# A change to a kernel

A Trainium2 kernel in Tile. Each change is traced through the code before it is run; then its result is given, and at the end why.

## The inputs

From the reference program:

~~~python
D_MODEL = 1024
BATCH = 1
SEQ = 256
DEPTH = 2
N_MIXERS = 2
N_POOL_LAYERS = (DEPTH + 1) // 2
N_MOBA_LAYERS = DEPTH // 2
POOL_WINDOWS = (2, 4, 8, 16)
N_POOL_GROUPS = len(POOL_WINDOWS)
POOL_GROUP = D_MODEL // N_POOL_GROUPS
HEAD_DIM = 64
N_HEADS = D_MODEL // HEAD_DIM
MOBA_BLOCK = 256
MOBA_TOPK = 3
Q_CHUNK = 128
NUM_BUCKETS = 32
MAX_DISTANCE = 1024
D_FF = 4 * D_MODEL
EPS = 1e-6
DEPTH_2 = 1
N_META = 16
GDN_HEADS = D_MODEL // 256
GDN_DK = 128
GDN_DV = 128
FOX_HEADS = D_MODEL // 128
FOX_DH = 64
D_MIX = GDN_HEADS * GDN_DV + FOX_HEADS * FOX_DH
CONV_K = 4
CHUNK = 64
BLOCK_Q = 128
D_FF_2 = -(-8 * D_MODEL // (3 * 256)) * 256
MASK_VALUE = -1e30
GDN_QKV = 2 * GDN_HEADS * GDN_DK + GDN_HEADS * GDN_DV
IN_SIZES = (GDN_HEADS * GDN_DK, GDN_HEADS * GDN_DK, GDN_HEADS * GDN_DV, GDN_HEADS * GDN_DV,
            GDN_HEADS, GDN_HEADS,
            FOX_HEADS * FOX_DH, FOX_HEADS * FOX_DH, FOX_HEADS * FOX_DH, FOX_HEADS)
D_IN = sum(IN_SIZES)
def setup_inputs(seed=0):
    out = dict(first_inputs(seed))
    for name, value in second_inputs(seed + 1).items():
        if name != "x":
            out[name + "_2"] = value
    return out
def setup_inputs(seed=0):
    import zlib
    import numpy as np
    out = dict(_drawn_inputs(seed))
    spreads = {}
    factors = {'norm_mix': 6.763,
     'norm_mlp': 3.533,
     'pool_scale': 3.283,
     'attn_norm_w_2': 3.532,
     'gdn_norm_w_2': 22.208,
     'ffn_norm_w_2': 12.621,
     'final_norm_w_2': 23.117,
     'fgate_b_2': 2.99}
    for name, (base, spread) in spreads.items():
        noise = np.random.default_rng([zlib.crc32(name.encode()), seed]).standard_normal(out[name].shape)
        drawn = base * np.exp(spread * noise) if base else spread * noise
        out[name] = __import__('jax').numpy.asarray(drawn.astype(out[name].dtype))
    for name, factor in factors.items():
        out[name] = (out[name] * factor).astype(out[name].dtype)
    return out
~~~

## The kernel

This version passes the check below. Parts that the changes do not touch are left out, as marked.

~~~python
import numpy as np
import concourse.bacc as bacc
import concourse.bass as bass
import concourse.tile as tile
from concourse import mybir
from concourse.bass_utils import run_bass_kernel_spmd
F32 = mybir.dt.float32
F32R = mybir.dt.float32r
I32 = mybir.dt.int32
AF = mybir.ActivationFunctionType
ALU = mybir.AluOpType
P = 128
D = 1024
KT = D // P
S = 256
NMETA = 16
T2 = NMETA + S
# ... lines 18 to 23 left out
GH = 4
# ... lines 25 to 29 left out
B_FIRST = 4 * 128
# ... lines 31 to 40 left out
C_FEAT = 0.6
T2K = 8
R_LEFT = 10
# ... lines 44 to 51 stand in the diff
F_INV = 6
R_INV = 1.6
S_AT, T_AT, V_AT = 1, 2, 3
# ... lines 55 to 63 left out
def shape_constants():
# ... lines 65 to 78 left out
    for g, w in enumerate(POOL_WINDOWS):
# ... lines 80 to 83 left out
        first = near / cnt[None, :] - own
        bd[:, B_FIRST + g * P:B_FIRST + (g + 1) * P] = first
        pooled1[0, g * S:g * S + P] = first.sum(0)
# ... lines 87 to 94 left out
    return np.eye(P, dtype=np.float32), bd, mk, onehot, pooled1
V_NMIX0, V_NMLP0, V_NMIX1, V_NMLP1, V_ATT, V_FFN, V_C = 0, 1, 2, 3, 4, 5, 6
V_B = 7
V_BG, V_POOL = 15, 16
def interleave(main, filler, ratio=None):
    owed = 0.0
    for r in main:
        owed += r if ratio is None else ratio
        while owed >= 1.0:
            owed -= 1.0
            next(filler, None)
    for _ in filler:
        pass
def filled(main, filler):
    owed = 0.0
    for r in main:
        owed += r
        while owed > 0:
            owed -= next(filler, owed)
    for _ in filler:
        pass
def costing(gen, cost):
    for _ in gen:
        yield cost
FIRST_STEPS = """
s101:mraw s001:mraw bn win2:acc s100:raw s000:raw wp:raw wph1 g2:split s00m0:acc ident s110:split s00m1
s10m0:acc g3 wpl1 win0:acc s11m0:mm s10m1 s00r win1:mm s010:split wph0 s00t s011:raw gate3 s111:mraw s10r g0:raw
gate2 s00c s01m0:tp phf1 phf2 wpl0 s10t phf0 s210:split s10c pst0 win3:tp pst1 phi1 plo1 phi0 s01m1 s11m1 pst2
s01r plo0 s211:mraw phf3 s11r pst3 phi3 g1 wu10 s01t s01c s300:split plo3 phi2 phf4 s11t s11c phf5 plo2 gate0
pst4 phf6 phf7 pst6 prod0:acc pst5 phi6 phi4 phi5 prod1:acc pst7 plo6 phi7 s21m0:acc plo4 s21m1 s21r po0 plo5
s301:split s21t tok0:mm:tp po3 po2 prod2:mm gate1 plo7 s21c po1 wuh10 tok1 prod3:acc sh0:raw tok2 tok3 po4 sh1
wul10 po5 tok4:tp:acc po6 tok5 add00 po7 s310:mraw add10 sq00 tok6 wu00 tok7 s30m0:acc add01 s30m1 add11 sq11
sq10 sq01 y1 col0 y2 s30r xn0v s30t s311:split wuh11 xn1v feat0:acc xn0a s30c feat1 feat2:mm feat3 col1 xn1a
mhf0 mhi0 s31m0:mm mhf1 mhi1 wuh00 sh2:mraw sh3 mlo0 up10 feat4:tp mlo1 wul11 up11 wul00 wuh01 s31m1 up00 feat5
wul01 col2 sh4:split s31r col3 mhf2 mhi2 s31t mlo2 s31c up01 mhf3 mhi3 up12 wu11 col4 mhf4 mlo3 mhi4 mlo4
feat6:tp sh5 up02 wu01 wuh12 wuh13 sh6:split col5 mhf5 wul12 feat7 mhi5 wul13 wuh02 mlo5 sh7 wul02 wuh03 up13
col6 up03 up14 mhf6 up15 col7 mhi6 mlo6 wul03 up04 mhf7 up05 wu21 up16 up06 mhi7 mlo7 up07 up17 wu20
"""
def build(tc, a, out):
    nc = tc.nc
    vec, act, pe, pool, sp = nc.vector, nc.scalar, nc.tensor, nc.gpsimd, nc.sync
    from contextlib import ExitStack
    ctx = ExitStack()
    with ctx:
        const = ctx.enter_context(tc.tile_pool(name="const", bufs=1))
# ... lines 140 to 142 left out
        work = ctx.enter_context(tc.tile_pool(name="work", bufs=2))
# ... lines 144 to 147 left out
        def acc_tile(name):
            return pacc.tile([P, 512], F32, tag="acc", name=name)
        def mm_tile(name):
            return pmm.tile([P, 512], F32, tag="mm", name=name)
# ... lines 152 to 163 left out
        def set_fences():
            fences[:] = [last_on(e) for e in (mybir.EngineType.DVE, mybir.EngineType.Activation)]
        def later():
            st = ExitStack()
            for f in fences:
                st.enter_context(tc.issue_after(f))
            return st
        class Chunk:
            def __init__(self, src, name, raw=None, spare=0, inmraw=0):
# ... lines 173 to 175 left out
                if raw is not None:
                    sp.dma_start(raw[2], src)
                    self.raw[0] = raw[2]
            def piece(self, i):
                if i not in self.pieces:
                    self.piece_hi(i)
                    self.piece_lo(i)
                return self.pieces[i]
            def load(self, c0):
                if c0 not in self.raw:
                    n = min(2048, self.src.shape[1] - c0)
                    self.raw[c0] = raw_piece(self.src[:, c0:c0 + n], f"{self.name}_r{c0}")
            def piece_hi(self, i):
                c0 = i // 2 * 2048
                self.load(c0)
                r = self.raw[c0][:, i % 2 * PIECE:(i % 2 + 1) * PIECE]
                if i < self.spare or i < self.inmraw:
                    if i < self.inmraw:
                        both = p1.tile([P, 2048], F32R, tag="mraw", name=f"{self.name}_m{i}", bufs=2)
                    else:
                        both = big_tile(f"{self.name}_p{i}", F32R)
                    hi, lo = both[:, :PIECE], both[:, PIECE:2 * PIECE]
                else:
                    hi = wsp.tile([P, PIECE], F32R, tag="whi", name=f"{self.name}_h{i}")
                    lo = wsp.tile([P, PIECE], F32R, tag="wlo", name=f"{self.name}_l{i}")
                self.pieces[i] = (hi, lo)
                with later():
                    act.activation(hi, r, AF.Copy)
            def piece_lo(self, i):
                hi, lo = self.pieces[i]
                r = self.raw[i // 2 * 2048][:, i % 2 * PIECE:(i % 2 + 1) * PIECE]
                with later():
                    vec.tensor_tensor(lo, r, hi.bitcast(F32), ALU.subtract)
# ... lines 209 to 212 left out
        def split_chunk(src, name, spare=0):
            return Chunk(src, name, spare=spare)
        def mm3(ps, l, r, first, last):
            pe.matmul(ps, l[0], r[0], start=first, stop=False)
# ... lines 217 to 228 left out
        def vcol(v):
            return vecs[:, v * KT:(v + 1) * KT]
        class InOrder:
            def __init__(self, pe):
                self.pe, self.last = pe, None
            def go(self, f, a, k):
                with ExitStack() as st:
                    if self.last is not None:
# ... lines 237 to 245 left out
        def rsqrt_guess(v, n, name, rows=P, scale=1.0):
            y = work.tile([P, n], F32, tag=f"rs_y{n}", name=f"{name}_y", bufs=4)[:rows]
            h = work.tile([P, n], F32, tag=f"rs_h{n}", name=f"{name}_h", bufs=2)[:rows]
            t = work.tile([P, n], F32, tag=f"rs_t{n}", name=f"{name}_t", bufs=2)[:rows]
            pool.tensor_tensor(y, v, halves_of[:rows, :n], ALU.pow)
            vec.tensor_scalar(h, v, -0.5 * scale, None, ALU.mult)
            return y, h, t
        def rsqrt_step(y, h, t, n, scale=1.0):
            if n == 1:
                vec.scalar_tensor_tensor(t, y, y, h, ALU.mult, ALU.mult)
            else:
                vec.tensor_tensor(t, y, y, ALU.mult)
# ... lines 258 to 266 stand in the diff
            t = work.tile([P, n], F32, tag=f"rs_t{n}", name=f"{name}_t", bufs=2)[:rows]
            vec.tensor_scalar(y.bitcast(I32), v.bitcast(I32), -0.5, RSQRT_MAGIC, ALU.mult, ALU.add)
            vec.tensor_scalar(h, v, -0.5, None, ALU.mult)
            for _ in range(3):
                y = rsqrt_step(y, h, t, n)
            return y
        def square_sum(src, ss, n, name, rows=P):
            sq = work.tile([P, 512], F32, tag="sq", name=f"{name}_sq{n}", bufs=1)
# ... lines 275 to 284 stand in the diff
            for n in range(2):
                c = slice(n * 512, (n + 1) * 512)
                vec.tensor_scalar(xn[:, c], xs[:, c], y, None, ALU.mult)
            return xn
        def sums_of(xs, name, rows=P):
            ss = ss_tile(name)
            for n in range(2):
                square_sum(xs[:, n * 512:(n + 1) * 512], ss, n, name, rows)
            return ss
        def transposed_h(xn, scale, shift, hi, lo, c0, name, rows=P):
            for g in range(2):
                tp = tp_tile(f"{name}_tp{g}")
                for k in range(4):
                    kt = 4 * g + k
                    pe.transpose(tp[:, k * P:k * P + rows], xn[:, kt * P:(kt + 1) * P], ident[:rows, :rows])
                modulated_group(tp, scale, shift, hi, lo, c0, g, name, rows)
        def pair_scaled(tp, scale, shift, kt, name, rows=P, eng=act):
            hf = work.tile([P, T2 + 4], F32, tag="prob", name=f"{name}_hf{kt}", bufs=4)[:, :T2]
            hf = hf[:, :2 * P].rearrange("p (k n) -> p k n", k=2)[:, :, :rows]
            for k in range(2):
                o, src = hf[:, k], tp[:, (kt + k) % 4 * P:(kt + k) % 4 * P + rows]
                col = slice(kt + k, kt + k + 1)
                if eng is vec:
                    vec.tensor_scalar(o, src, scale[:, col], shift[:, col], ALU.mult, ALU.add)
                elif shift is None:
                    act.activation(o, src, AF.Copy, scale=scale[:, col])
                else:
                    act.activation(o, src, AF.Identity, bias=shift[:, col], scale=scale[:, col])
            return hf
        def pair_split(hf, hi, lo, c0, kt, rows=P):
            ks = slice(kt, kt + 2)
            h_ap = hi[:, ks, c0:c0 + rows]
            vec.tensor_copy(h_ap, hf)
            vec.tensor_tensor(lo[:, ks, c0:c0 + rows], hf, h_ap.bitcast(F32), ALU.subtract)
        def modulated_group(tp, scale, shift, hi, lo, c0, g, name, rows=P):
            for kt in (4 * g, 4 * g + 2):
                pair_split(pair_scaled(tp, scale, shift, kt, name, rows), hi, lo, c0, kt, rows)
        def hl_tiles(name, n):
            hi = big_tile(f"{name}_hi", F32R)[:, :KT * n].rearrange("p (k n) -> p k n", k=KT)
            lo = big_tile(f"{name}_lo", F32R)[:, :KT * n].rearrange("p (k n) -> p k n", k=KT)
            return hi, lo
        p1ctx = ExitStack()
        ctx.callback(p1ctx.close)
        p1 = p1ctx.enter_context(tc.tile_pool(name="p1", bufs=1))
# ... lines 329 to 334 left out
        act.activation(cact, vcol(V_C), AF.Silu)
        act.activation(c32[:, :, 0], vcol(V_C), AF.Silu)
        modcol = [const.tile([P, 4 * KT], F32, name=f"modcol{i}") for i in range(2)]
        gates = {}
        COL_OF = {0: 0, 1: 1, 3: 2, 4: 3}
        def gate_tile(i, j):
            if (i, j) not in gates:
                gates[i, j] = p1.tile([P, D], F32, tag="gate", name=f"gate{i}{j}", bufs=2)
            return gates[i, j]
# ... lines 344 to 349 left out
        def column(i, s, kt, w):
            dst = column_of(i, s, kt)
            vec.tensor_tensor_reduce(out=w, in0=w, in1=crow, scale=1.0, scalar=bias_of(i, s, kt), op0=ALU.mult,
# ... lines 353 to 365 left out
        def gate_units(i, j):
            units = []
            for hf in range(2):
                st = {}
                def unit(q, hf=hf, st=st):
# ... lines 371 to 373 left out
                    if q == 0:
                        st["ac"] = t2k(f"macc{i}{j}{hf}")
                    ac = st["ac"]
                    for k in range(4):
                        kt = 4 * q + k
                        w = r[:, k * 512:(k + 1) * 512]
                        if kt == 0:
                            vec.tensor_scalar(ac, w, cact[:, kt:kt + 1], None, ALU.mult)
                        else:
                            vec.scalar_tensor_tensor(ac, w, cact[:, kt:kt + 1], ac, ALU.mult, ALU.add)
                    if q == 0:
                        return
                    def sums(ac=ac):
                        tp = tp_tile(f"mps{i}{j}{hf}")
                        pe.matmul(tp, ones, ac, start=True, stop=True)
# ... lines 389 to 391 left out
                    if delay[0]:
                        sums_due.append(sums)
# ... lines 394 to 399 left out
        def add_to_x(ps, tok, n, gate, ss, name):
            xs = x[:, tok, n * 512:(n + 1) * 512]
            if callable(gate):
                gate = gate()
            if gate is None:
                vec.tensor_tensor(xs, ps, xs, ALU.add)
            else:
                tmp = t2k(f"{name}_t")
                vec.tensor_tensor(tmp, ps, gate[:, n * 512:(n + 1) * 512], ALU.mult)
                vec.tensor_tensor(xs, tmp, xs, ALU.add)
# ... lines 410 to 417 stand in the diff
                if final is not None:
                    src = [big_tile(f"{name}_q{t}")[:, :D] for t in range(2)]
                xn = [big_tile(f"{name}_xn{t}")[:, :D] for t in range(2)]
                tps = [None, None]
                ys = {}
                def add(t, n):
                    c = slice(n * 512, (n + 1) * 512)
                    add_to_x(ac[t, n], t, n, gate, None, f"{name}{t}{n}")
                    if final is not None:
                        vec.tensor_tensor(src[t][:, c], x[:, t, c], final[:, c], ALU.mult)
                def squares(t, n):
                    c = slice(n * 512, (n + 1) * 512)
# ... lines 430 to 436 stand in the diff
                        r = work.tile([P, 1], F32, tag="ssv", name=f"{name}r{t}", bufs=4)
                        vec.tensor_scalar(v[:, 0:1], ss[t][:, 0:1], ss[t][:, 1:2], D * EPS, ALU.add, ALU.add)
# ... lines 439 to 449 stand in the diff
                    for kt in range(KT):
                        pe.transpose(tps[t][kt // 4][:, kt % 4 * P:(kt % 4 + 1) * P], xn[t][:, kt * P:(kt + 1) * P], ident)
                def scaled(t, kt):
                    return pair_scaled(tps[t][kt // 4], scale, shift, kt, f"{name}{t}")
                def split(hf, t, kt):
                    pair_split(hf, *h, c0 + t * P, kt)
# ... lines 456 to 527 stand in the diff
        inorder.__enter__()
        bands = big_tile("bands")[:, :B_N]
        sp.dma_start(bands, a["bands"])
        halves = [slice(hf * 512, (hf + 1) * 512) for hf in range(2)]
        def first_tile(where, name):
            if where == "split":
# ... lines 534 to 537 left out
        def pair_sums(ss, name):
            v = work.tile([P, 2], F32, tag="ssv2", name=f"{name}_v", bufs=2)
            for t in range(2):
                vec.tensor_scalar(v[:, t:t + 1], ss[t][:, 0:1], ss[t][:, 1:2], D * EPS, ALU.add, ALU.add)
            return v
        crp = [acc_tile(f"crow{hf}") for hf in range(2)]
        ones1p = [acc_tile(f"ones1p{hf}") for hf in range(2)]
        for ps, c0 in ((crp, 0), (ones1p, D)):
            for hf in range(2):
                pe.matmul(ps[hf], ones[:1], rows0[:1, c0 + hf * 512:c0 + (hf + 1) * 512], start=True, stop=True)
        ss = [sums_of(x[:, t], f"n0{t}") for t in range(2)]
        y0 = rsqrt_col(pair_sums(ss, "n0"), 2, "n0", scale=32.0)
        for hf, c in enumerate(halves):
            act.activation(crow[:, c], crp[hf], AF.Silu)
        ones1 = [t2k(f"ones1{hf}") for hf in range(2)]
        for hf in range(2):
            act.activation(ones1[hf], ones1p[hf], AF.Copy)
        steps = {}
        loaded = {}
        banks = {"acc": acc_tile, "mm": mm_tile, "tp": tp_tile}
# ... lines 558 to 560 left out
        HALVES = ((0, 0), (0, 1), (1, 0), (1, 1), (2, 1), (3, 0), (3, 1))
        sums32 = {}
        secr = {}
        def section_load(sec, hf, q, where):
            src = a["w_mods"][HALVES.index((sec, hf)), q]
            r = loaded[sec, hf, q] = first_tile(where, f"wms{sec}{hf}{q}")
            for k in range(2):
                sp.dma_start(r[k], src[:, k * 1024:(k + 1) * 1024])
        def section_product(sec, hf, q, where=None):
# ... lines 570 to 572 left out
            for k in range(4):
                rows = slice(32 * k, 32 * k + 32)
                pe.matmul(ps[rows], c32[:, 4 * q + k], r[k // 2][:, k % 2 * 512:(k % 2 + 1) * 512], start=q == 0,
                          stop=q == 1)
        def section_rows(sec, hf):
            t = secr[sec, hf] = t2k(f"secr{sec}{hf}")
            act.activation(t, sums32[sec, hf], AF.Copy)
# ... lines 580 to 583 left out
        def section_columns(sec, hf):
# ... lines 585 to 587 left out
            if s == 2:
                vec.tensor_tensor(gate[:, h4], col, vcol(V_BG)[:, h4], ALU.add)
                vec.tensor_tensor(gate[:, h4], gate[:, h4], vcol(V_POOL)[:, h4], ALU.mult)
# ... lines 591 to 598 left out
        def column_load(which, kt, where=None):
# ... lines 600 to 602 left out
        def pooling(o, l, g):
            band = bands[:, B_BAND + g * P:B_BAND + (g + 1) * P]
            first = bands[:, B_FIRST + g * P:B_FIRST + (g + 1) * P]
            prev = bands[:, B_PREV + g * PADW:B_PREV + (g + 1) * PADW]
            pe.matmul(o[:, :P], l[0], first, start=True, stop=True)
# ... lines 608 to 619 left out
        hfs = {}
# ... lines 621 to 643 left out
        gate = const.tile([P, KT], F32, name="gate0")
        g1 = {}
        xadd = {}
        ss = [ss_tile(f"pool{t}") for t in range(2)]
# ... lines 648 to 652 left out
        def pool_gated(kt):
            hfs[kt] = work.tile([P, T2 + 4], F32, tag="prob", name=f"pool_o{kt}", bufs=4)[:, :S]
# ... lines 655 to 670 left out
        ys = []
# ... lines 672 to 679 left out
        def normalize(t, eng):
            if t not in xn:
                xn[t] = big_tile(f"mlp0_xn{t}")[:, :D]
            if eng is vec:
                vec.tensor_scalar(xn[t][:, :512], x[:, t, :512], ys[0][:, t:t + 1], None, ALU.mult)
            else:
                act.activation(xn[t][:, 512:], x[:, t, 512:], AF.Copy, scale=ys[0][:, t:t + 1])
        def by_feature(kt, where=None):
# ... lines 688 to 691 left out
        mlp0_h = hl_tiles("mlp0", S)
        wus = [Chunk(a["w_up00"][c], f"wu0{c}", spare=(0, 4)[c]) for c in range(NUP)]
        ups = {}
        def mlp_scaled(kt):
            hfs[kt] = work.tile([P, T2 + 4], F32, tag="prob", name=f"mlp0_hf{kt}", bufs=4)[:, :S]
            act.activation(hfs[kt], xnT[kt // 2][:, kt % 2], AF.Identity,
                           bias=modcol[0][:, 2 * KT + kt:2 * KT + kt + 1], scale=modcol[0][:, 3 * KT + kt:3 * KT + kt + 1])
        def up_first_chunk(c, kt):
            for t in range(2):
                if kt == 0:
                    ups[c, t] = acc_tile(f"up0{c}{t}")
                hl = [p[:, kt, t * P:(t + 1) * P] for p in mlp0_h]
# ... lines 704 to 707 left out
        for sec, hf in HALVES:
# ... lines 709 to 718 left out
        for i in range(2):
            step(f"wph{i}", wp.piece_hi, i)
            step(f"wpl{i}", wp.piece_lo, i)
        for kt in range(KT):
# ... lines 723 to 726 left out
            if kt < 4:
                step(f"g{kt}", column_load, 0, kt)
                step(f"gate{kt}", gate_sum, kt)
# ... lines 730 to 735 left out
            step(f"mhi{kt}", to_hi, mlp0_h, kt)
            step(f"mlo{kt}", to_lo, mlp0_h, kt)
        for t in range(2):
# ... lines 739 to 741 left out
            step(f"xn{t}v", normalize, t, vec)
            step(f"xn{t}a", normalize, t, act)
        step("y1", norm_factors, True)
        step("y2", norm_factors, False)
        for c in range(NUP):
            for i in range(4):
                if i % 2 == 0:
                    step(f"wu{c}{i // 2}", wus[c].load, i * PIECE)
                step(f"wuh{c}{i}", wus[c].piece_hi, i)
                step(f"wul{c}{i}", wus[c].piece_lo, i)
            for kt in range(KT):
                step(f"up{c}{kt}", up_first_chunk, c, kt)
        wu02 = split_chunk(a["w_up_0"][0], "wu02")
        last_load = [None]
        def last_chunk(c0):
            wu02.load(c0)
# ... lines 758 to 760 left out
        for word in FIRST_STEPS.split():
            name, *where = word.split(":")
# ... lines 763 to 767 left out
        set_fences()
        pending = gate_units(0, 1) + pair_units(1, 0) + gate_units(1, 0) + pair_units(1, 1) + gate_units(1, 1)
        ride_after = []
        def ride(left):
            if len(pending) > left:
                with later(), tc.issue_after(ride_after[0]) if ride_after else ExitStack():
# ... lines 774 to 776 left out
        def ws_steps(w, h, ft, ps, c0=0, n=S, grain=4):
            for kt in range(KT):
                mm3(ps, w(ft * PIECE + kt * P, P), hl(h, kt, slice(c0, c0 + n)), kt == 0, kt == KT - 1)
                if (kt + 1) % grain == 0:
                    yield
# ... lines 782 to 791 stand in the diff
                pass
        def split_to(dst_hi, dst_lo, src):
            act.activation(dst_hi, src, AF.Copy)
            vec.tensor_tensor(dst_lo, src, dst_hi.bitcast(F32), ALU.subtract)
        def rows_steps(nchunk, chunk, aT, name, before_last, tiles=None, hold=False):
            tiles = tiles or (acc_tile, acc_tile)
            ac = {(t, n): tiles[t](f"{name}{t}{n}") for t in range(2) for n in range(2)}
            def one(j, w, k, t, n, kk):
                c = k * D + n * 512
                mm3(ac[t, n], aT(j, k, t), w(c, 512), j == 0 and k == 0, j == nchunk - 1 and k == kk - 1)
            for j in range(nchunk):
# ... lines 803 to 809 left out
                else:
                    for k in range(kk):
                        w.piece(k)
                    if before_last:
                        before_last()
                    def last(t):
# ... lines 816 to 822 stand in the diff
                        return ac, last(1)
                    yield from last(1)
            return ac
        def drain(gen):
            while True:
                try:
                    next(gen)
                except StopIteration as e:
                    return e.value
        def prefetch(w, n=4):
            def go():
                for i in range(n):
                    w.piece(i)
            return go
        def mlp(i, h, w0, wn, at, ahead=None):
            def act2(src, name):
                n = src.shape[1]
                r = t2k(f"{name}r")[:, :n]
                act.activation(r, src, AF.Relu)
# ... lines 842 to 854 left out
            def up_first():
                ab = a_tile(0)
                for t in range(2):
                    ps = mm_tile(f"up{i}0{t}")
                    token_major(w0, h, t * P, P, ps)
# ... lines 860 to 866 left out
            def up(j):
                w = ahead if i == 0 and j == NUP else split_chunk(a[f"w_up_{i}"][j - (1, NUP)[i == 0]], f"wu{i}{j}")
                ab = a_tile(j)
                for pr in range(2):
                    ps = mm_tile(f"up{i}{j}{pr}")
# ... lines 872 to 886 left out
            def chunk(j):
                at(j)
                nxt = max(j + 1, len(acts)) if j != 1 or i else 0
                if nxt < 8 and nxt not in acts:
                    acts[nxt] = up(nxt)
# ... lines 892 to 898 stand in the diff
            m = work.tile([P, 1], F32, tag="pmax", name=f"{name}_m", bufs=4)
            nm = work.tile([P, 1], F32, tag="pnmax", name=f"{name}_nm", bufs=4)
            sm = work.tile([P, 1], F32, tag="psum", name=f"{name}_s", bufs=4)
            rs = work.tile([P, 1], F32, tag="prs", name=f"{name}_rs", bufs=4)
            vec.tensor_tensor_reduce(out=p, in0=ps, in1=bias, scale=1.0, scalar=-3e38, op0=ALU.add, op1=ALU.max,
# ... lines 904 to 910 left out
        def rel_bias_vector():
            rb = t2k("rb")[:32, :NH]
            oh = t2k("oh")[:32, :384]
            sp.dma_start(rb, a["rel_bias"])
            sp.dma_start(oh, a["onehot"])
            ps = tp_tile("rbps")
            pe.matmul(ps[:NH, :384], rb, oh, start=True, stop=True)
            wv = t2k("wv")[:NH, :384]
            vec.tensor_copy(wv[:, :256], ps[:NH, :256])
            vec.memset(wv[:, 256:], NEG)
            sp.dma_start(toep, wv)
        def attention(i, h, w0, wn):
# ... lines 923 to 926 left out
            ohl = hl_tiles("att_o", S)
            toep_ap = toep[:, :]
            st = {}
            def values(w, t):
                ps = mm_tile(f"v0{t}")
                token_major(w, h, t * P, P, ps)
                act.activation(vt[:, t, :512], ps, AF.Copy)
            def quarter_values(w, q):
                ps = mm_tile(f"v1{q}")
# ... lines 936 to 942 left out
                act.activation(vt[:, :, c0:c0 + 256], ps.rearrange("p (t d) -> p t d", t=2), AF.Copy)
                riding()
            def project(w, half, which, pr):
                dst, sc = ((qT, 0.125), (kT, 1.0))[which]
                ps = mm_tile(f"qk{which}{half}{pr}")
                for q in range(2):
                    yield from costing(ws_steps(w, h, 2 * pr + q, ps[:, q * S:(q + 1) * S], grain=2), 0.64)
# ... lines 950 to 952 left out
                ride_after[:] = [last_on(mybir.EngineType.DVE)]
                act.activation(o4, p4[:, :, ::-1] if which == 0 else p4, AF.Copy, scale=sc)
# ... lines 955 to 959 left out
            def scores(pr):
                heads = (2 * pr, 2 * pr + 1)
                Ts, pss = [], []
                for hd in heads:
# ... lines 964 to 966 left out
                    Ts.append(T)
                    pss.append(tp_tile(f"s{hd}"))
                for t, o in ((0, 0), (1, P)):
                    n = P * (t + 1)
                    for e, ps in enumerate(pss):
                        rows = slice(64 * e, 64 * e + 64)
                        pe.matmul(ps[:, o:o + n], qT[rows, pr, t * P:(t + 1) * P], kT[rows, pr, :n],
                                  start=True, stop=True)
                for hd, T, ps in zip(heads, Ts, pss):
                    both = t2k(f"sm{hd}")
                    st[hd] = []
                    for t, o in ((0, 0), (1, P)):
                        n = P * (t + 1)
                        st[hd].append(softmax_rows(ps[:, o:o + n], T[:, 256 - n:], n, f"sm{hd}{t}", both[:, o:o + n]))
            def transposes(hd):
                pp = st[hd]
                tp = acc_tile(f"pt{hd}")
# ... lines 984 to 988 left out
                act.activation(pt, tp[:, :384], AF.Copy)
                st[hd] = pt
            def pv(pr):
                po = acc_tile(f"pv{pr}")
                pts = [st.pop(2 * pr + e) for e in range(2)]
                for b, c in ((0, slice(0, 2 * P)), (1, slice(P, 2 * P))):
                    for e in range(2):
                        hd = 2 * pr + e
                        src = pts[e][:, 0:2 * P] if b == 0 else pts[e][:, 2 * P:3 * P]
                        pe.matmul(po[64 * e:64 * e + 64, c], vt[:, b, hd * 64:(hd + 1) * 64], src, start=b == 0, stop=b == 1)
# ... lines 999 to 1003 left out
            def wo(j, t):
                if t == 0:
                    wos.append(split_chunk(a["w_o"][j], f"wo{j}", spare=3 * j))
                ts = slice(t * P, (t + 1) * P)
                if j == 0:
# ... lines 1009 to 1015 stand in the diff
                        yield 1.28
            events = []
            for pr in range(NH // 2):
# ... lines 1019 to 1024 left out
            def beside(steps):
                for cost in steps:
                    clock[0] += cost
                    while events and events[0][0] <= clock[0]:
                        _, _, f, n = events.pop(0)
                        f(n)
            def until_head(hd):
                while any(e[1] <= hd for e in events):
                    _, _, f, n = events.pop(0)
# ... lines 1034 to 1043 left out
            for steps in todo[:2]:
                for _ in steps:
                    pass
            for steps in todo[2:]:
                beside(steps)
            todo = all_projects(1)
            w1 = split_chunk(a["w_v"][1], "wv1")
            for steps in (todo[0], todo[1], quarter_values(w1, 0), todo[2], todo[3], quarter_values(w1, 1)):
                beside(steps)
            beside(wo(0, 0))
            wn.piece(0)
            wn.piece(1)
            steps = wo(1, 0)
            for k in range(4):
                until_head(9 + 2 * k)
                next(steps)
            next(steps, None)
# ... lines 1061 to 1065 left out
            last = next(i for i in reversed(nc.cur_bb.bb.instructions) if i.engine == mybir.EngineType.PE)
            def rest():
                for j in range(2):
                    steps = wo(j, 1)
                    while True:
                        with tc.issue_after(last):
                            try:
                                next(steps)
                            except StopIteration:
                                break
                        yield
            return wops, rest()
# ... lines 1078 to 1090 stand in the diff
            return row
        early = {}
        def meta(j):
            if j == 5:
                early["nf"] = wide_row(a["norm_final"], "nf")
                early["u"] = hl_tiles("u", T2)
                xm = big_tile("xm")[:NMETA, :D]
                sp.dma_start(xm, a["meta"])
                transposed_h(normed(xm, sums_of(xm, "um", NMETA), "um", NMETA), vcol(V_ATT), None, *early["u"], 0, "um",
                             NMETA)
        wfv = split_chunk(a["w_zv"][1], "wfv")
# ... lines 1102 to 1111 stand in the diff
        sp.dma_start(masks, a["masks"])
        triu = masks[:, M_TRIU:M_TRIU + P]
        gt = masks[:, M_GT:M_GT + P]
# ... lines 1115 to 1118 left out
        CH = [(0, NMETA), (NMETA, P), (NMETA + P, P)]
# ... lines 1120 to 1122 left out
        gv = vz[:, :4 * T2].rearrange("p (h n) -> p h n", h=4)
        fv = vz[:, 4 * T2:4 * T2 + 1024].rearrange("p (t d) -> p t d", t=2)
        zb = big_tile("gz")
# ... lines 1126 to 1135 stand in the diff
        sp.dma_start(wsr, a["w_small"])
        act.activation(wsh, wsr, AF.Copy)
        vec.tensor_tensor(wsl, wsr, wsh.bitcast(F32), ALU.subtract)
        grow = p2.tile([P, 16], F32, name="grow")
        sp.dma_start(grow, a["gate_consts"].partition_broadcast(P))
        ps = acc_tile("small")
        for kt in range(KT):
# ... lines 1143 to 1154 left out
        def gate_chain():
# ... lines 1156 to 1158 left out
            tp = acc_tile("smtp")[:, :48].rearrange("p (i n) -> p i n", i=3)
# ... lines 1160 to 1163 left out
            for i, n in ((slice(0, 1), NMETA), (slice(1, 3), P)):
# ... lines 1165 to 1181 left out
            fc = acc_tile("fc")
# ... lines 1183 to 1193 left out
        def conv_proj(chunk, dst, ci):
            w = split_chunk(a["w_in"][ci], f"wi{chunk}")
            for h in range(4):
                ps = mm_tile(f"cp{chunk}{h}")[:, :T2]
                yield from costing(ws_steps(w, u, h, ps, 0, T2, 2), 0.68)
# ... lines 1199 to 1202 left out
                act.activation(cb[:, 3:3 + T2], ps, AF.Copy)
                act.activation(y, ps, AF.Copy, scale=cw[:, 3:4])
# ... lines 1205 to 1208 left out
        hold = [big_tile(f"hold{i}")[:, :2048].rearrange("p (s h n) -> p s h n", s=4, h=GH) for i in range(2)]
# ... lines 1210 to 1456 left out
        def fox():
# ... lines 1458 to 1489 left out
            def pv(h):
# ... lines 1491 to 1495 left out
                def products(c, v, src, start, stop):
                    for e in range(2):
                        hs = slice((h - 1 + e) * 64, (h + e) * 64)
                        pe.matmul(po[64 * e:64 * e + 64, c], v[:, hs], src(*pts[e]), start=start, stop=stop)
# ... lines 1500 to 1523 left out
            for j in range(FH):
# ... lines 1525 to 1530 left out
                next(own, None)
            wz = split_chunk(a["w_zv"][0], "wz")
            wout0 = split_chunk(a["w_out"][1], "wout0")
            wouts.append(wout0)
            own = [delta_gate(wz, gnw, t, (mm_tile, acc_tile)[t](f"z{t}")) for t in range(2)]
            for n in range(8):
                yield next(own[n % 2])
                if n >= 6:
                    next(own[n % 2], None)
# ... lines 1540 to 1544 left out
            set_fences()
            for _ in range(8):
                next(wo)
                yield 1.28
        def urgent(gen):
            while True:
                with tc.high_priority():
                    try:
                        r = next(gen)
# ... lines 1554 to 1556 left out
        def early_gates():
            yield from gate_chain()
# ... lines 1559 to 1562 left out
        def rounds(fill, *gens):
            gens = list(gens)
            while gens:
                for g in list(gens):
                    if next(g, gens) is gens:
                        gens.remove(g)
                yield fill
        def gdn():
            yield F_KEYS
            yield from rounds(F_KEY, *(gdn_keys(i) for i in range(3)))
            yield from rounds(F_SYS, gdn_norms())
            yield from rounds(F_INV, *(gdn_system(i) for i in range(3)))
            def rest():
                yield from gdn_lengths()
                for _ in range(REST):
# ... lines 1578 to 1580 left out
                for i in range(3):
                    yield from gdn_values(i)
                yield from gdn_state(0)
            yield from rounds(R_INV, *(gdn_inverse(i) for i in range(3)), rest())
            state1, state2 = gdn_state(1), gdn_state(2)
            out1, out2 = gdn_out(1), gdn_out(2)
            for fill in F_ST1:
                next(state1)
                yield fill
            next(state2)
            next(out1)
            yield F_ST2[0]
            next(state2)
            yield F_ST2[1]
            next(out2)
            yield from until("z")
            next(out1)
            next(out2)
            yield F_ST2[2]
            next(out1)
            yield F_ST2[3]
            next(out2)
# ... lines 1603 to 1606 left out
        def mixed(j, k, t):
            src = out_tile(("ofox", "ogdn")[j])
            return src[:, 0, k, t * P:(t + 1) * P], src[:, 1, k, t * P:(t + 1) * P]
# ... lines 1610 to 1620 stand in the diff
        def swi(ps, name):
            sg = t4("tmp", name, 6).rearrange("p h n -> p (h n)")
            act.activation(sg[:, :S], ps[:, :S], AF.Silu)
            vec.tensor_tensor(sg[:, S:], sg[:, :S], ps[:, S:], ALU.mult)
            return sg[:, S:]
        def gate_up_first():
            w = wg0
            ab = fa_tile(0)
            for t in range(2):
                ps = mm_tile(f"gu0{t}")
                token_major(w, fh, t * P, P, ps)
# ... lines 1632 to 1638 left out
        def gate_up(j):
            w = split_chunk(a["w_gu"][j - 1], f"wgu{j}")
            ab = fa_tile(j)
            for ft in range(2):
                ps = mm_tile(f"gu{j}{ft}")
                for q in range(2):
                    weights_stationary(w, fh, 2 * ft + q, ps[:, q * S:(q + 1) * S])
# ... lines 1646 to 1653 left out
        ac = drain(rows_steps(NJ, fchunk, lambda j, k, t: (facts[j][:, 0, k, t * P:(t + 1) * P],
                                                           facts[j][:, 1, k, t * P:(t + 1) * P]), "fd", None))
        ss = [ss_tile(f"fd{t}") for t in range(2)]
        for t in range(2):
            for n in range(2):
                add_to_x(ac[t, n], t, n, None, ss[t], f"fd{t}{n}")
        for t in range(2):
            y = row_rstd(ss[t], f"fin{t}")
# ... lines 1662 to 1665 left out
def layout(inp):
# ... lines 1667 to 1677 left out
    def rowchunk(w, rows):
        k, n = w.shape
        return f(w.reshape(k // rows, rows // P, P, n).transpose(0, 2, 1, 3).reshape(k // rows, P, (rows // P) * n))
# ... lines 1681 to 1749 left out
~~~

## The check

Each version is built for the chip and then run in the instruction-level simulator with its race detector on. The run must end, and the outputs must be finite and agree with the reference within bounds. A version can fail by a data race, a semaphore race, a deadlock, NaN or inf, wrong values, a read of memory that it has not written, or a refusal by the build. The simulator fills memory that was never written with NaN and refuses most reads of bytes that still belong to an earlier tile. Tile gives a tile its slot at its first write; tiles of one tag take their slots in the order in which the code first writes them, while other ready work may be reordered; a deadlock over slots is found when the kernel is built.

## Change 1, to the kernel above

~~~diff
--- before.py
+++ after.py
@@ -44,8 +44,8 @@
 R_FROM = 4
 SHARE = 1
 NUP = 2
-R_HOLD = 6
-R_HOLDU = 7
+R_HOLD = 3
+R_REST = 8
 F_KEYS = 9
 F_KEY = 2
 F_SYS = 1
@@ -258,9 +258,12 @@
                 vec.tensor_tensor(t, t, h, ALU.mult)
             vec.scalar_tensor_tensor(y, t, 1.5 * scale, y, ALU.add, ALU.mult)
             return y
-        def rsqrt_col(v, n, name, rows=P, scale=1.0):
+        def rsqrt_col(v, n, name, rows=P, scale=1.0, beside=None):
             if n <= 2:
-                return rsqrt_step(*rsqrt_guess(v, n, name, rows, scale), n, scale)
+                guess = rsqrt_guess(v, n, name, rows, scale)
+                if beside:
+                    beside()
+                return rsqrt_step(*guess, n, scale)
             assert scale == 1.0
             y = work.tile([P, n], F32, tag=f"rs_y{n}", name=f"{name}_y", bufs=4)[:rows]
             h = work.tile([P, n], F32, tag=f"rs_h{n}", name=f"{name}_h", bufs=2)[:rows]
@@ -275,10 +278,10 @@
             act.activation(sq[:rows], src, AF.Square, accum_out=ss[:rows, n:n + 1])
         def ss_tile(name):
             return work.tile([P, 2], F32, tag="ss", name=f"{name}_ss", bufs=4)
-        def row_rstd(ss, name, rows=P):
+        def row_rstd(ss, name, rows=P, beside=None):
             v = work.tile([P, 1], F32, tag="ssv", name=f"{name}_v", bufs=4)
             vec.tensor_scalar(v[:rows], ss[:rows, 0:1], ss[:rows, 1:2], D * EPS, ALU.add, ALU.add)
-            return rsqrt_col(v[:rows], 1, name, rows, 32.0)
+            return rsqrt_col(v[:rows], 1, name, rows, 32.0, beside)
         def normed(xs, ss, name, rows=P):
             y = row_rstd(ss, name, rows)
             xn = big_tile(f"{name}_xn")[:rows, :D]
@@ -410,8 +413,8 @@
             if ss is not None:
                 square_sum(xs, ss, n, name)
         VA = {mybir.EngineType.DVE, mybir.EngineType.Activation}
-        def boundary(ac, gate, scale, shift, h, c0, name, final=None, ahead=None):
-            with tc.manual_schedule(engines=VA | {mybir.EngineType.PE} if ahead else VA):
+        def boundary(ac, gate, scale, shift, h, c0, name, ahead, final=None):
+            with tc.manual_schedule(engines=VA | {mybir.EngineType.PE}):
                 ss = [ss_tile(f"{name}{t}") for t in range(2)]
                 sq = [ss_tile(f"{name}q{t}") for t in range(2)] if final is not None else ss
                 src = [x[:, t] for t in range(2)]
@@ -430,7 +433,7 @@
                     square_sum(x[:, t, c], ss[t], n, f"{name}{t}")
                     if final is not None:
                         square_sum(src[t][:, c], sq[t], n, f"{name}q{t}")
-                def normalize(t):
+                def normalize(t, beside=None):
                     if final is not None:
                         z = work.tile([P, 1], F32, tag="y32", name=f"{name}y32{t}", bufs=4)
                         v = work.tile([P, 2], F32, tag="ssw", name=f"{name}w{t}", bufs=4)
@@ -439,11 +442,11 @@
                         vec.reciprocal(r, v[:, 0:1])
                         vec.tensor_scalar(v[:, 1:2], sq[t][:, 0:1], sq[t][:, 1:2], 1024.0, ALU.add, ALU.mult)
                         vec.tensor_scalar(v[:, 1:2], v[:, 1:2], r, D * EPS, ALU.mult, ALU.add)
-                        y = rsqrt_col(v, 2, f"{name}z{t}")
+                        y = rsqrt_col(v, 2, f"{name}z{t}", beside=beside)
                         vec.tensor_scalar(z, y[:, 0:1], y[:, 1:2], 1024.0, ALU.mult, ALU.mult)
                         ys[t] = y[:, 0:1]
                     else:
-                        z = row_rstd(ss[t], f"{name}{t}")
+                        z = row_rstd(ss[t], f"{name}{t}", beside=beside)
                     vec.tensor_scalar(xn[t][:, :512], src[t][:, :512], z, None, ALU.mult)
                     act.activation(xn[t][:, 512:], src[t][:, 512:], AF.Copy, scale=z)
                     tps[t] = [tp_tile(f"{name}_tp{t}{g}") for g in range(2)]
@@ -456,72 +459,66 @@
                 def products(n):
                     for _ in range(n):
                         next(ahead[0], None)
-                def order_u():
-                    for kt in range(0, KT, 2):
-                        split(scaled(0, kt), 0, kt)
-                    normalize(1)
-                    for kt in range(0, KT, 2):
-                        split(scaled(1, kt), 1, kt)
-                    set_fences()
-                    with later():
-                        for t in range(2):
-                            vec.tensor_scalar(x[:, t], src[t], ys[t], 32.0, ALU.mult, ALU.mult)
                 add(0, 0)
                 squares(0, 0)
                 add(0, 1)
                 squares(0, 1)
-                if ahead:
-                    w = ahead[1]
-                    if final is not None:
-                        products(R_HOLDU)
-                        w.piece_hi(3)
-                        add(1, 0)
-                        add(1, 1)
-                        normalize(0)
-                        squares(1, 0)
-                        squares(1, 1)
-                        w.piece_lo(3)
-                        products(8)
-                        order_u()
-                        return h
+                w = ahead[1]
+                if final is not None:
+                    products(R_REST + 1)
+                    normalize(0)
+                    products(5)
+                    w.piece_hi(3)
+                    add(1, 0)
+                    hfs = [scaled(0, kt) for kt in (0, 2)]
+                    squares(1, 0)
+                    add(1, 1)
+                    squares(1, 1)
+                    split(hfs[0], 0, 0)
+                    split(hfs[1], 0, 2)
+                    hfs = [scaled(0, kt) for kt in (4, 6)]
+                    products(6)
+                    normalize(1, lambda: w.piece_lo(3))
+                    products(4)
+                    split(hfs[0], 0, 4)
+                    split(hfs[1], 0, 6)
+                elif w is not None:
                     products(R_HOLD)
                     w.piece_hi(2)
                     normalize(0)
                     products(8)
                     w.piece_lo(2)
-                    split(scaled(0, 0), 0, 0)
-                    split(scaled(0, 2), 0, 2)
-                    hf = scaled(0, 4)
-                    hf2 = scaled(0, 6)
+                    for kt in range(0, KT, 2):
+                        split(scaled(0, kt), 0, kt)
                     w.piece_hi(3)
                     add(1, 0)
                     squares(1, 0)
-                    split(hf, 0, 4)
-                    split(hf2, 0, 6)
                     add(1, 1)
                     squares(1, 1)
                     w.piece_lo(3)
                     normalize(1)
-                    for kt in range(0, KT, 2):
-                        split(scaled(1, kt), 1, kt)
-                    set_fences()
-                    return h
-                normalize(0)
-                add(1, 0)
-                split(scaled(0, 0), 0, 0)
-                squares(1, 0)
-                add(1, 1)
-                hf1 = scaled(0, 2)
-                squares(1, 1)
-                split(hf1, 0, 2)
-                hf = scaled(0, 4)
-                hf2 = scaled(0, 6)
-                split(hf, 0, 4)
-                normalize(1)
-                split(hf2, 0, 6)
+                else:
+                    products(R_REST - 1)
+                    normalize(0)
+                    products(1)
+                    add(1, 0)
+                    hfs = [scaled(0, kt) for kt in (0, 2)]
+                    squares(1, 0)
+                    split(hfs[0], 0, 0)
+                    split(hfs[1], 0, 2)
+                    add(1, 1)
+                    hf = scaled(0, 4)
+                    squares(1, 1)
+                    split(hf, 0, 4)
+                    hf = scaled(0, 6)
+                    normalize(1, lambda: split(hf, 0, 6))
                 for kt in range(0, KT, 2):
                     split(scaled(1, kt), 1, kt)
-            set_fences()
+                set_fences()
+                if final is not None:
+                    with later():
+                        for t in range(2):
+                            vec.tensor_scalar(x[:, t], src[t], ys[t], 32.0, ALU.mult, ALU.mult)
             return h
         inorder = tc.manual_schedule(engines={mybir.EngineType.SP, mybir.EngineType.DVE, mybir.EngineType.Activation,
                                               mybir.EngineType.Pool, mybir.EngineType.PE})
@@ -782,10 +779,10 @@
         def weights_stationary(w, h, ft, ps, c0=0, n=S):
             for _ in ws_steps(w, h, ft, ps, c0, n):
                 pass
-        def tm_steps(w, h, tok0, m, ps):
+        def tm_steps(w, h, tok0, m, ps, grain=2):
             for kt in range(KT):
                 mm3(ps, hl(h, kt, slice(tok0, tok0 + m)), w(kt * 512, 512), kt == 0, kt == KT - 1)
-                if kt % 2:
+                if (kt + 1) % grain == 0:
                     yield
         def token_major(w, h, tok0, m, ps):
             for _ in tm_steps(w, h, tok0, m, ps):
@@ -816,7 +813,7 @@
                         for n in range(2):
                             for k in range(kk):
                                 one(j, w, k, t, n, kk)
-                                if k % 2:
+                                if k % 2 or t:
                                     yield j
                     yield from last(0)
                     if hold:
@@ -892,7 +889,7 @@
                 return split_chunk(a["w_down"][i, j], f"wd{i}{j}", spare=(4, 2)[i] if j == 7 else 0), 4
             return drain(rows_steps(8, chunk, lambda j, k, t: (acts[j][:, 0, k, t * P:(t + 1) * P],
                                                                acts[j][:, 1, k, t * P:(t + 1) * P]),
-                                    f"dn{i}", prefetch(wn, (4, 3)[i]), hold=i > 0))
+                                    f"dn{i}", prefetch(wn, (4, 3)[i]), hold=True))
         def softmax_rows(ps, bias, n, name, p=None):
             if p is None:
                 p = work.tile([P, T2 + 4], F32, tag="prob", name=f"{name}_p", bufs=4)[:, :n]
@@ -1009,7 +1006,7 @@
                     for n in range(2):
                         wops[t, n] = (mm_tile, acc_tile)[t](f"wo{t}{n}")
                 for m in range(8):
-                    k, n = (m // 2, m % 2) if j else (m % 4, m // 4)
+                    k, n = (m // 2, m % 2) if j and t == 0 else (m % 4, m // 4)
                     mm3(wops[t, n], hl(ohl, 4 * j + k, ts), wos[j](k * D + n * 512, 512), j == 0 and k == 0,
                         j == 1 and k == 3)
                     if m % 2:
@@ -1078,13 +1075,13 @@
         def mods(i, which):
             return [modcol[i][:, c * KT:(c + 1) * KT] for c in (2 * which + 1, 2 * which)]
         wv0 = split_chunk(a["w_v"][0], "wv0")
-        ac = mlp(0, mlp0_h, None, wv0, lambda j: rel_bias_vector() if j == 1 else None, wu02)
-        h = boundary(ac, lambda: gates[0, 1], *mods(1, 0), hl_tiles("att1", S), 0, "att1")
+        ac, rest = mlp(0, mlp0_h, None, wv0, lambda j: rel_bias_vector() if j == 1 else None, wu02)
+        h = boundary(ac, lambda: gates[0, 1], *mods(1, 0), hl_tiles("att1", S), 0, "att1", (rest, None))
         wu1 = Chunk(a["w_up0"], "wu10", inmraw=2)
         ac, rest = attention(1, h, wv0, wu1)
         while len(pending) > 4:
             ride(4)
-        h = boundary(ac, lambda: gates[1, 0], *mods(1, 1), hl_tiles("mlp1", S), 0, "mlp1", ahead=(rest, wu1))
+        h = boundary(ac, lambda: gates[1, 0], *mods(1, 1), hl_tiles("mlp1", S), 0, "mlp1", (rest, wu1))
         def wide_row(src, name):
             row = big_tile(name)[:, :D]
             sp.dma_start(row, src.partition_broadcast(P))
@@ -1102,10 +1099,19 @@
         ac, rest = mlp(1, h, wu1, wfv, meta)
         u = uhi, ulo = early["u"]
         fvp = mm_tile("fvm")[:NMETA]
+        fvps = []
         def ahead():
             yield from rest
-            yield from tm_steps(wfv, u, 0, NMETA, fvp)
-        boundary(ac, lambda: gates[1, 1], vcol(V_ATT), None, u, NMETA, "u", early["nf"], ahead=(ahead(), wfv))
+            meta = tm_steps(wfv, u, 0, NMETA, fvp, 1)
+            for _ in range(6):
+                yield next(meta)
+            fvps.append(mm_tile("fv0"))
+            first = tm_steps(wfv, u, NMETA, P, fvps[0], 1)
+            for _ in range(4):
+                yield next(first)
+            yield from meta
+            yield from first
+        boundary(ac, lambda: gates[1, 1], vcol(V_ATT), None, u, NMETA, "u", (ahead(), wfv), early["nf"])
         p1ctx.close()
         p2 = ctx.enter_context(tc.tile_pool(name="p2", bufs=1, reuse_waits="tile"))
         masks = p2.tile([P, M_N], F32, name="masks")
@@ -1126,10 +1132,10 @@
         zg = zb[:, :1024].rearrange("p (t h d) -> p t h d", t=2, h=GH)
         fvm = zb[:NMETA, 1024:1536]
         act.activation(fvm, fvp, AF.Copy)
+        fvps.append(mm_tile("fv1"))
+        token_major(wfv, u, NMETA + P, P, fvps[1])
         for t in range(2):
-            ps = mm_tile(f"fv{t}")
-            token_major(wfv, u, NMETA + t * P, P, ps)
-            act.activation(fv[:, t], ps, AF.Copy)
+            act.activation(fv[:, t], fvps[t], AF.Copy)
         wsr = row272("wsr")[:, :KT * 16]
         wsh = p2.tile([P, GH * P], F32R, tag="tmp", name="wsh", bufs=6)[:, :KT * 16]
         wsl = p2.tile([P, GH * P], F32R, tag="tmp", name="wsl", bufs=6)[:, :KT * 16]
@@ -1610,11 +1616,11 @@
         wg0 = split_chunk(a["w_gu0"], "wgu0")
         wouts = []
         wo = rows_steps(2, lambda j: (split_chunk(a["w_out"][0], "wout1", spare=3) if j else wouts[0], 4), mixed, "wout",
-                        prefetch(wg0), (mm_tile, acc_tile))
+                        prefetch(wg0), (mm_tile, acc_tile), hold=True)
         with tc.manual_schedule(engines={mybir.EngineType.PE}):
             filled(urgent(gdn()), fox())
-        ac = drain(wo)
-        fh = boundary(ac, None, vcol(V_FFN), None, hl_tiles("f", S), 0, "f")
+        ac, rest = drain(wo)
+        fh = boundary(ac, None, vcol(V_FFN), None, hl_tiles("f", S), 0, "f", (rest, None))
         NJ = DFF2 // 256
         def fa_tile(j):
             return big_tile(f"fa{j}", F32R)[:, :1024].rearrange("p (s k n) -> p s k n", s=2, k=2)
~~~

### Trace

**Step 1. The diff in order.**
- Constants: `R_HOLD` 6→3; `R_HOLDU` replaced by `R_REST = 8`.
- `rsqrt_col`, `row_rstd`: optional `beside` callback between guess and step; tags rs_y/rs_h/rs_t unchanged.
- `boundary`: `ahead` becomes mandatory and PE is always in the manual schedule. It gets three bodies (final, w given, w None), with new counts of `products` and new places for `split`, `piece_hi`, `piece_lo`.
- `tm_steps`: `grain=2` parameter.
- `rows_steps`: in `last(t)`, yields on every k when t is 1.
- `mlp`: `hold=True` for both layers, so it returns `(ac, rest)`.
- `wo`: matmul order for j=1, t=1.
- Callers: att1, mlp1, u and f pass `(rest, ...)`; the u caller gets a new generator with `fvps[0]` ("fv0", tag mm) filled inside the boundary.
- After the boundary: only `fv1` is computed; both are copied to `fv`.
- `wo` of the second layer: `hold=True`, drained to `ac, rest`.

**Step 2. `beside` and the rsqrt tiles.** The n<=2 path writes y with `pool.tensor_tensor`, h with `vec.tensor_scalar`, then runs the callback, then the step. The callback touches neither y, h nor t. Tile orders Pool's y before DVE's read. `n` is 1 or 2 in every caller that passes `beside`. Closed.

**Step 3. How many yields does a held `rest` give?** `last(1)` runs n=0,1 and k=0..3 with kk=4 (the chunk function returns `..., 4`). With `if k % 2 or t`, t=1 yields after each product: 8 yields. `R_REST` = 8 matches. In the att1 and f bodies `products(R_REST - 1)` then `products(1)` gives 7+1 = 8. The last product completes `ac[1, 1]`, and `add(1, 0)`, `add(1, 1)` come after. Token tile 0's sums come from `last(0)`, drained before the boundary. Closed.

**Step 4. mlp1 body.** `rest()` of attention emits `wo(0,1)` and `wo(1,1)`, 8 products each, yielding on odd m: 4+4 yields. `products(3)` + `products(8)` drains it before `add(1, 0)`. The `wo` order change for t=1 is m%4, m//4: n=0 runs k=0..3, then n=1. Start is `j == 0 and k == 0`, stop is `j == 1 and k == 3`, each met once per n. `wu1` has `inmraw=2`; pieces 2 and 3 get hi then lo in the boundary, with nothing of `wu1` read there. Closed.

**Step 5. Generator of the u boundary.** `PIECE` follows from `both[:, PIECE:2 * PIECE]` on a 2048-column tile: 1024. `tm_steps` reads `w(kt * 512, 512)`, so kt 0,1 use piece 0; 2,3 piece 1; 4,5 piece 2; 6,7 piece 3. `prefetch(wn, (4, 3)[i])` with i=1 makes pieces 0..2 of `wfv`. Piece 3 is left to the boundary. With grain 1, each `next` emits one kt. The sequence is:
- nexts 1–8: `rest`
- 9–14: meta kt0..5
- 15–18: fv0 kt0..3
- 19–20: meta kt6, kt7
- 21–24: fv0 kt4..7

**Step 6. The u body against that sequence.**
- `products(R_REST + 1)` = 9: nexts 1–9, ending with meta kt0. `u` columns 0..15 were written by `transposed_h` in `meta(5)`. Fine.
- `normalize(0)`, then `products(5)`: nexts 10–14, meta kt1..5, pieces 0..2. Fine.
- `w.piece_hi(3)` creates both tiles, stores `self.pieces[i] = (hi, lo)` and writes only hi.
- `split(hfs[0], 0, 0)` and `split(hfs[1], 0, 2)` write `u` kt0..3, columns 16..143.
- `products(6)`: nexts 15–20. Nexts 15–18 read kt0..3 of those columns, just written. Nexts 19 and 20 are meta kt6 and kt7.

Question: is the lo half of piece 3 written by then? The only call is `normalize(1, lambda: w.piece_lo(3))`, which stands after `products(6)`. `piece(3)` would not write it either: `if i not in self.pieces` is false after `piece_hi(3)`. The accessor's body is left out, but the only printed writer is `vec.tensor_tensor(lo, r, hi.bitcast(F32), ALU.subtract)` in `piece_lo`. The body of `mm3` past its first matmul is also left out; its name and the hi/lo pairs point to a product with `r[1]`. This alone leans on unseen lines, so a second place is checked.

**Step 7. `products(4)`, nexts 21–24.** These are fv0 kt4..7, reading `hl(h, kt, slice(16, 144))`. Which lines write `u` hi/lo at kt4..7, columns 16..143? Only `split(hfs[0], 0, 4)` and `split(hfs[1], 0, 6)`, through `pair_split(hf, *h, c0 + t * P, kt)` with c0=16. Both stand after `products(4)`.

The printed first matmul of `mm3`, `pe.matmul(ps, l[0], r[0], ...)`, has l[0] = hi of `u`, so this read needs no unseen line of `mm3`. `meta(5)` wrote only columns 0..15 of each kt, so the tile has its slot while columns 16..143 of kt4..7 hold nothing of this tile's.

**Step 8. Could reordering save it?** Tile derives dependencies from program order. The reads are traced first, so the later DVE copies become write-after-read and must wait for the matmuls. PE is also in `manual_schedule`, keeping its written order. No schedule puts the writes first. The bytes are fresh (NaN in the simulator) or an earlier tile's in the `big` pool, whose read is refused.

**Step 9. Remaining places.** PSUM tag mm: `fvp`, then `fv0`, then `fv1`. `act.activation(fvm, fvp, ...)` reads `fvp` before `fv1` is written, so with two slots `fv1` takes `fvp`'s bank; the mm count is left out. `fvp` and `fv0` accumulate alternately but are separate tiles, and two live PSUM tiles never share a bank, so fv0's `start` at kt0 does not clear meta's bits; the Trainium skill's PSUM page limits that clear to the written bank. The `f` boundary is as in step 3. `x` is scaled after all reads of `src`. Closed.

**Step 10. Weighing.** Two ordering faults stand in the u boundary. The first in PE order is meta kt6 against lo of piece 3, where a tile not yet first-written is read; the build might stop there over the slot. The second, fv0 kt4..7 against unsplit columns of `u`, is certain from printed lines. Both are reads of memory without a write behind them, rather than races, since Tile still orders what it sees. The forecast is a read of never-written or foreign data, with a build deadlock as the lesser possibility for the lo tile.

Verdict before the run: it reads memory that it has not written, or goes out of bounds (chance of passing: 4 in 100).

### Result

The version read memory that it had not written, or went out of bounds.

~~~text
RuntimeError: Attempt to read data for sbuf tensor wfv_l3_5586 (id: 909) accessed memory that's potentially conflicting with
  - wd17_l2_5441 (line 200, 
~~~

## Trying a fix

Step 6 found this: `wfv_l3` is the lo half of piece 3, and meta kt6 reads it while its bytes still belong to `wd17_l2`. The message is cut after line 200. A repair must put `piece_lo(3)` first; step 7's unsplit columns are mended too.

~~~diff
--- before.py
+++ after.py
@@ -478,9 +478,9 @@
                     split(hfs[1], 0, 2)
                     hfs = [scaled(0, kt) for kt in (4, 6)]
-                    products(6)
+                    products(4)
                     normalize(1, lambda: w.piece_lo(3))
-                    products(4)
                     split(hfs[0], 0, 4)
                     split(hfs[1], 0, 6)
+                    products(6)
                 elif w is not None:
                     products(R_HOLD)
~~~

The counts become 9, 5, 4 and 6, still 24. Nexts 15 to 18 read only split kt0..3 and early pieces; nexts 19 to 24 now follow `piece_lo(3)` and both splits. The transposes of `normalize(1)` move ahead of meta kt6 and kt7 on PE, but depend on neither. No tile is added. The main risk is a fault in left-out lines or in the later `f` boundary that this stop hid. Chance of passing: 84 in 100.

The patched version passed the check.

The run confirms that the reported read is gone; the patched version was not run on a chip. The patch cures the fault, since each half of piece 3 and each column of `u` is written ahead of its matmul in program order. It also changes the order on PE: meta kt6 and kt7 no longer stand before the transposes of `normalize(1)` in PE order. No run tested either reordering alone: `piece_lo(3)` ahead of meta kt6, or the two `split` calls ahead of fv0 kt4..7.

## Why change 1 failed

The rule that decides, from the check's statement, is that most reads of bytes still belonging to an earlier tile are refused, this matmul's read among them. Before the change, `products(R_HOLDU)` stopped after kt5, `w.piece_hi(3)` and later `w.piece_lo(3)` followed, and `products(8)` then read kt6 and kt7; fv0 ran after the boundary. On a chip the faulty order would be harmful (not run): stale low parts and unsplit `u` columns, because nothing makes a read wait for a write traced after it.

The trace in hindsight. The reported fault was found in step 6, and step 5's sequence decided it: the failing counts 9 + 5 + 6 + 4 = 24 recount correctly. Step 6 rested on left-out lines of `mm3` for the use of the low half; the message settles that use. The map from kt to piece in step 5 rests on the accessor, whose body is left out; the message, which names `wfv_l3`, agrees with it. Step 10's lesser possibility of a build deadlock is settled too: the version built, and the simulator refused the read. Step 7's second fault was not reported, because the run stopped earlier; the patched version does not have it, as its last `products(6)` stands after both splits. Step 9's slot count for tag mm stays unprinted.

To carry over. When a generator of matmuls is interleaved by counted `next` calls with split-half weight or activation writes, number every `next`, map each to its kt and piece, and check that both halves and the right columns are written before that number.
